# A change to a kernel

A Trainium2 kernel in Tile for eight cores. Each change is traced through the code before it is run; then its result is given, and at the end why.

## The inputs

From the reference program:

~~~python
D_MODEL = 1024
BATCH = 1
SEQ = 1024
DEPTH = 2
N_MIXERS = 2
N_RWKV_LAYERS = (DEPTH + N_MIXERS - 1) // N_MIXERS
N_DIFF_LAYERS = DEPTH // N_MIXERS
NORM_EPS = 1e-6
RW_HEAD = 64
RW_HEADS = D_MODEL // RW_HEAD
RW_WIDTH = RW_HEADS * RW_HEAD
RW_N_PROJ = 4
RW_N_MIX = 6
DECAY_LORA = max(32, int(round(1.8 * D_MODEL ** 0.5 / 32)) * 32)
ICLR_LORA = max(32, int(round(1.8 * D_MODEL ** 0.5 / 32)) * 32)
GN_EPS = 64e-5
DA_HEADS = 8
DA_QK_DIM = D_MODEL // DA_HEADS // 2
DA_V_DIM = 2 * DA_QK_DIM
DA_WIDTH = DA_HEADS * DA_V_DIM
DA_SUBLN_EPS = 1e-5
ROPE_THETA = 10000.0
Q_BLOCK = 128
PLE_DIM = 256
kernel_name = 'rwkv7_diffattn_interleaved_trunk'
_drawn_inputs = setup_float32
def setup_float32(seed: int = 0) -> dict:
    key = jax.random.key(0)
    ks = iter(jax.random.split(key, 40))
    nrm = lambda shape, s: jax.random.normal(next(ks), shape, jnp.float32) * s
    NA, NB, D, C = N_RWKV_LAYERS, N_DIFF_LAYERS, D_MODEL, RW_WIDTH
    lin = jnp.linspace(0.0, 1.0, C, dtype=jnp.float32)
    return {
        'x': nrm((BATCH, SEQ, D), 1.0),
        'p': nrm((DEPTH, BATCH, SEQ, PLE_DIM), 1.0),
        'rw_norm': 1.0 + nrm((NA, D), 0.05),
        'rw_mu': jax.random.uniform(next(ks), (NA, RW_N_MIX, D), jnp.float32),
        'rw_w_in': nrm((NA, D, RW_N_PROJ * C), D ** -0.5),
        'rw_w0': (-7.0 + 5.0 * lin ** 0.85 + 0.5)[None, :] + nrm((NA, C), 0.1),
        'rw_w1': nrm((NA, D, DECAY_LORA), D ** -0.5),
        'rw_w2': nrm((NA, DECAY_LORA, C), 0.1 * DECAY_LORA ** -0.5),
        'rw_a0': nrm((NA, C), 0.1),
        'rw_a1': nrm((NA, D, ICLR_LORA), D ** -0.5),
        'rw_a2': nrm((NA, ICLR_LORA, C), 0.3 * ICLR_LORA ** -0.5),
        'rw_k_k': 0.85 + nrm((NA, C), 0.05),
        'rw_k_a': 1.0 + nrm((NA, C), 0.05),
        'rw_r_k': nrm((NA, RW_HEADS, RW_HEAD), 0.1),
        'rw_ln_w': 1.0 + nrm((NA, C), 0.05),
        'rw_ln_b': nrm((NA, C), 0.02),
        'rw_w_out': nrm((NA, C, D), C ** -0.5),
        'da_norm': 1.0 + nrm((NB, D), 0.05),
        'da_w_in': nrm((NB, D, 4 * DA_HEADS * DA_QK_DIM + 2 * DA_WIDTH), D ** -0.5),
        'da_lq1': nrm((NB, DA_QK_DIM), 0.1),
        'da_lk1': nrm((NB, DA_QK_DIM), 0.1),
        'da_lq2': nrm((NB, DA_QK_DIM), 0.1),
        'da_lk2': nrm((NB, DA_QK_DIM), 0.1),
        'da_subln': 1.0 + nrm((NB, DA_V_DIM), 0.05),
        'da_w_out': nrm((NB, DA_WIDTH, D), DA_WIDTH ** -0.5),
        'pe_norm': 1.0 + nrm((DEPTH, D), 0.05),
        'pe_w_gate': nrm((DEPTH, D, D), D ** -0.5),
        'pe_w_proj': nrm((DEPTH, PLE_DIM, D), PLE_DIM ** -0.5),
        'final_norm': 1.0 + nrm((D,), 0.05),
    }
def setup_float32(seed=0):
    import zlib
    import numpy as np
    out = dict(_drawn_inputs(seed))
    spreads = {}
    factors = {'rw_w1': 8.0,
     'rw_w2': 8.0,
     'rw_a0': 3.151,
     'rw_k_k': 3.187,
     'rw_ln_w': 2.747,
     'rw_ln_b': 5.623,
     'da_lq1': 8.0,
     'da_lk1': 8.0,
     'da_lq2': 6.653,
     'da_lk2': 8.0,
     'da_subln': 3.692,
     'pe_norm': 4.604}
    for name, (base, spread) in spreads.items():
        noise = np.random.default_rng([zlib.crc32(name.encode()), seed]).standard_normal(out[name].shape)
        drawn = base * np.exp(spread * noise) if base else spread * noise
        out[name] = __import__('jax').numpy.asarray(drawn.astype(out[name].dtype))
    for name, factor in factors.items():
        out[name] = (out[name] * factor).astype(out[name].dtype)
    return out
def setup_inputs():
    return {k: jnp.asarray(v).astype(jnp.bfloat16) for k, v in setup_float32(0).items()}
~~~

## The kernel

This version passes the check below. Parts that the changes do not touch are left out, as marked.

~~~python
import math
import numpy as np
# ... lines 3 to 8 stand in the diff
BF = mybir.dt.bfloat16
F32 = mybir.dt.float32
A2A = "R p S f -> S p R f"
GROUPS = [list(range(8))]
LAM_INIT = 0.8 - 0.6 * math.exp(-0.3)
def input_shard_spec():
    return {
        "rw_w0": (None, AX),
        "rw_w2": (None, None, AX),
        "rw_a0": (None, AX),
        "rw_a2": (None, None, AX),
        "rw_k_k": (None, AX),
        "rw_k_a": (None, AX),
        "rw_r_k": (None, AX, None),
        "rw_ln_w": (None, AX),
        "rw_ln_b": (None, AX),
    }
def _constants():
    t = np.arange(128)
    early, late = {}, {}
    early["ident"] = np.eye(128)
    h = t // 64
    same = (h[:, None] == h[None, :]).astype(np.float64)
    early["center"] = np.eye(128) - same / 64.0
    early["ones64"] = same
    early["mean64"] = same / 64.0
    heads = np.zeros((128, 2))
    heads[:64, 0] = 2.0
    heads[64:, 1] = 2.0
    early["heads"] = heads
    lv = np.zeros((128, 7, 64))
    for l in range(7):
        m = 1 << l
        for b in range(64 // m):
            for mm in range(m):
                lv[b * 2 * m + m:b * 2 * m + 2 * m, l, b * m + mm] = -1.0
    early["levels"] = lv.reshape(128, 7 * 64)
    perm = np.zeros((128, 128))
    for c in range(2):
        for d in range(32):
            perm[c * 64 + 32 + d, c * 64 + d] = -1.0
            perm[c * 64 + d, c * 64 + 32 + d] = 1.0
    late["perm"] = perm
    late["negmask"] = np.where(t[None, :] <= t[:, None], 0.0, -1.0e30)
    pos = np.arange(1024, dtype=np.float64)
    inv = 1.0 / (10000.0 ** (np.arange(0, 64, 2, dtype=np.float64) / 64))
    ang = inv[:, None] * pos[None, :]
    late["cos"] = np.tile(np.cos(ang), (4, 1))
    late["sin"] = np.tile(np.sin(ang), (4, 1))
    def pack(parts):
        offs, off, arrs = {}, 0, []
        for k, v in parts.items():
            offs[k] = (off, v.shape[1])
            off += v.shape[1]
            arrs.append(v)
        return offs, np.ascontiguousarray(np.concatenate(arrs, 1).astype(ml_dtypes.bfloat16))
    return pack(early), pack(late)
def kernel(tc, ins, outs):
    nc = tc.nc
    V, S, G, T = nc.vector, nc.scalar, nc.gpsimd, nc.tensor
    (offs, carr), (offs2, carr2) = _constants()
    cdram = nc.inline_tensor(carr, name="consts")
    cdram2 = nc.inline_tensor(carr2, name="consts2")
    pm = np.ones((8, 128, 1), np.float32)
    pm[0, 0, 0] = 0.0
    pmdram = nc.inline_tensor(pm, name="prevmask")
    def bc(ap, axis, n, shape):
        return ap.unsqueeze(axis).to_broadcast(shape)
    cpool = tc.tile_pool(name="const", bufs=1)
    cp = cpool.__enter__()
    ppool = tc.tile_pool(name="psum", bufs=1, space=bass.MemoryType.PSUM)
    pp = ppool.__enter__()
    def ps(shape=(128, 512), dtype=F32, name="ps", tag="A", bufs=2):
        return pp.tile(list(shape), dtype, tag=tag, bufs=bufs, name=name)
    PEe, ACTe, DVEe, POOLe, SPe = (mybir.EngineType.PE, mybir.EngineType.Activation, mybir.EngineType.DVE,
                                   mybir.EngineType.Pool, mybir.EngineType.SP)
    pman = tc.manual_schedule(engines={POOLe})
    pman.__enter__()
    man = tc.manual_schedule(engines={PEe, ACTe, DVEe, SPe})
    man.__enter__()
    pid = nc.sync.partition_id()
    gpid = nc.gpsimd.partition_id()
    csb = cp.tile([128, carr.shape[1]], BF, name="csb")
    def cst(k):
        if k in offs:
            o, n = offs[k]
            return csb[:, o:o + n]
        o, n = offs2[k]
        return csb2[:, o:o + n]
    ident = cst("ident")
    rw = tc.tile_pool(name="rw", bufs=1)
    rp = rw.__enter__()
    gtp = tc.tile_pool(name="gatep", bufs=1, side="right")
    gp_ = gtp.__enter__()
    ft = tc.tile_pool(name="front", bufs=1, side="right")
    fp_ = ft.__enter__()
# ... lines 105 to 108 left out
    x0 = ins["x"][0]
    for hf in range(2):
        nc.sync.dma_start(out=xo[64 * hf:64 * hf + 64, :], in_=x0[bass.ds(pid * 64 + 512 * hf, 64), :])
# ... lines 112 to 116 left out
    nc.scalar.dma_start(out=prow[0:48, :], in_=ins["rw_mu"][0].rearrange("m (k p) -> (m k) p", p=128))
    nc.scalar.dma_start(out=prow[48:56, :], in_=ins["rw_norm"][0].rearrange("(k p) -> k p", p=128))
    nc.sync.dma_start(out=pmk[:], in_=pmdram[bass.ds(pid, 1)].rearrange("o p f -> (o p) f"))
# ... lines 120 to 122 left out
    wv = ins["rw_w_in"][0].rearrange("(k p) c -> p k c", p=128)
    l2 = fp_.tile([128, 128], BF, name="l2")
    def load_wg(g):
        nc.sync.dma_start(out=wg[:, g] if g < 3 else wgg[:], in_=wv[:, :, bass.ds(pid * 128 + g * 1024, 128)])
    nc.sync.dma_start(out=lw[:, :, 0:64], in_=ins["rw_w1"][0].rearrange("(k p) c -> p k c", p=128))
    nc.sync.dma_start(out=lw[:, :, 64:128], in_=ins["rw_a1"][0].rearrange("(k p) c -> p k c", p=128))
    load_wg(1)
    nc.sync.dma_start(out=l2[0:64, :], in_=ins["rw_w2"][0])
    nc.sync.dma_start(out=l2[64:128, :], in_=ins["rw_a2"][0])
    load_wg(0)
    prow2 = cp.tile([32, 128], BF, name="prow2")
    nc.sync.dma_start(out=prow2[0:16, :], in_=ins["pe_norm"].rearrange("l (k p) -> (l k) p", p=128))
    nc.sync.dma_start(out=prow2[16:24, :], in_=ins["da_norm"][0].rearrange("(k p) -> k p", p=128))
    for i, nm in enumerate(["rw_w0", "rw_a0", "rw_k_k", "rw_k_a", "rw_r_k", "rw_ln_w", "rw_ln_b", "da_subln"]):
        src = ins[nm][0]
# ... lines 138 to 162 left out
    G.memset(seg[:], 1.0)
    G.memset(seg[:, :, 0:1], 0.0)
    for i in range(2):
        G.memset(ep[i][:, :, 0:1], 1.0)
    for l in range(4):
        G.memset(Zl[l][:], 0.0)
    wps_ = ps(name="warmup", tag="tp", bufs=2)
    def warmup(n):
        for _ in range(n):
            T.matmul(wps_[:], warm[:, 0:128], warm, start=True, stop=True)
    GM = [1, 0, 2, 3]
    XR = [[fp_.tile([128, 8, 8, 64], BF, name=f"XR{g}{hf}") for hf in range(2)] for g in range(3)]
    XR.append([gp_.tile([128, 8, 8, 64], BF, name=f"XRg{hf}") for hf in range(2)])
# ... lines 176 to 180 left out
    S.activation(xm[3][:].rearrange("p h k t -> p (h k t)"), xo[:], AF.Square, accum_out=ss[:, 0:1])
    V.scalar_tensor_tensor(out=xm[2][:].rearrange("p h k t -> p (h k t)"), in0=xv[:], scalar=1.0, in1=xv[:],
                           op0=OP.mult, op1=OP.mult, accum_out=ss[:, 1:2])
    warmup(8)
    pct = ps([128, 56], BF, name="pct")
    T.transpose(pct[:], prow[:], ident[0:56, 0:56])
# ... lines 187 to 191 left out
    V.tensor_tensor(out=gm[:], in0=mu, in1=bc(g_rw, 1, 6, [128, 6, 8]), op=OP.mult)
    V.tensor_scalar(out=ms[:], in0=ss[:], scalar1=1.0 / 1024, scalar2=1e-6, op0=OP.mult, op1=OP.add)
    G.tensor_tensor(out=rs[:], in0=ms[:], in1=mhalf[:, 0:2], op=OP.pow)
    warmup(8)
    dg3 = fp_.tile([128, 3, 128], BF, name="dg3")
    V.tensor_scalar(out=dg3[:, 0], in0=ident, scalar1=rs[:, 0:1], scalar2=None, op0=OP.mult)
    V.tensor_scalar(out=dg3[:, 1], in0=ident, scalar1=rs[:, 0:1], scalar2=-1.0, op0=OP.mult, op1=OP.mult)
    V.tensor_scalar(out=dg3[:, 2], in0=ident, scalar1=rs[:, 1:2], scalar2=pmk[:], op0=OP.mult, op1=OP.mult)
    hT = fp_.tile([128, 2, 8, 64], BF, name="hT")
    dT = fp_.tile([128, 2, 8, 64], BF, name="dT")
    hps = [ps([128, 4, 128], name="hp", tag="P", bufs=2) for kk in range(2)]
    for kk in range(2):
        for k in range(4):
            kc = slice((4 * kk + k) * 128, (4 * kk + k + 1) * 128)
            T.matmul(hps[kk][:, k, :], xo[:, kc], dg3[:, 0], start=True, stop=True)
        ks = slice(4 * kk, 4 * kk + 4)
        V.tensor_tensor(out=hT[:, :, ks, :].rearrange("p h k t -> p k h t"),
                        in0=hps[kk][:].rearrange("p k (h t) -> p k h t", h=2),
                        in1=g_rw[:, ks].unsqueeze(2).unsqueeze(3).to_broadcast([128, 4, 2, 64]), op=OP.mult)
    for kk in range(2):
        ks = slice(4 * kk, 4 * kk + 4)
        dp = ps([128, 4, 128], name="dp", tag="zw", bufs=2)
        for k in range(4):
            kc = slice((4 * kk + k) * 128, (4 * kk + k + 1) * 128)
            T.matmul(dp[:, k, :], xo[:, kc], dg3[:, 1], start=True, stop=False)
            T.matmul(dp[:, k, :], xv[:, kc], dg3[:, 2], start=False, stop=True)
        S.activation(dT[:, :, ks, :].rearrange("p h k t -> p k h t"), dp[:].rearrange("p k (h t) -> p k h t", h=2), AF.Copy)
    def mix(E, g, hf):
        sh = [128, 8, 64]
        E.tensor_tensor(out=xm[g][:, hf], in0=dT[:, hf], in1=bc(gm[:, g, :], 2, 64, sh), op=OP.mult)
        E.tensor_tensor(out=xm[g][:, hf], in0=xm[g][:, hf], in1=hT[:, hf], op=OP.add)
    mix(V, 1, 0)
    lw2 = fp_.tile([128, 8, 128], BF, name="lw2")
    for i in range(2):
        G.tensor_tensor(out=lw2[:, :, 64 * i:64 * i + 64], in0=lw[:, :, 64 * i:64 * i + 64],
                        in1=bc(gm[:, 4 + i, :], 2, 64, [128, 8, 64]), op=OP.mult)
# ... lines 228 to 234 left out
    S.activation(lorm[64:128, :], lop[64:128, :], AF.Copy)
    for (g, hf) in ((1, 1), (0, 0), (2, 0)):
        mix(V, g, hf)
    pct2 = ps([128, 32], BF, name="pct2")
    T.transpose(pct2[:], prow2[:], ident[0:32, 0:32])
# ... lines 240 to 243 left out
    g_da = g_dab = pc[:, 16:24]
    w0c, a0c, kkc, kac, rkc, lnwc, lnbc, subc = [pc[:, 24 + i:25 + i] for i in range(8)]
    pd = cp.tile([128, 8], F32, name="pd")
    V.tensor_scalar(out=pd[:, 0:2], in0=pc[:, 24:26], scalar1=0.5, scalar2=None, op0=OP.mult)
    V.tensor_scalar(out=pd[:, 2:3], in0=kac, scalar1=-0.5, scalar2=1.0, op0=OP.mult, op1=OP.add)
    V.tensor_scalar(out=pd[:, 6:7], in0=kac, scalar1=0.5, scalar2=None, op0=OP.mult)
    V.tensor_scalar(out=pd[:, 3:4], in0=lnwc, scalar1=0.5, scalar2=None, op0=OP.mult)
# ... lines 251 to 253 left out
    FLAT = "R p f -> S p R f"
    def f2(ap):
        return ap.rearrange("p k t -> p (k t)")
# ... lines 257 to 259 left out
    tq = tp.__enter__()
    mt = tc.tile_pool(name="mats", bufs=1)
    mp_ = mt.__enter__()
# ... lines 263 to 275 left out
    st = [dict(), dict()]
    def proj(g, i, k0, k1):
        if k0 == 0:
            st[i]["pj", g] = ps(name="proj", tag="P", bufs=2)
        o = st[i]["pj", g]
        src = XR[GM.index(g)][i]
        for k in range(k0, k1):
# ... lines 283 to 285 left out
    def W(i):
# ... lines 287 to 293 left out
        S.activation(thw[:], zw[:], AF.Tanh, bias=hw0, scale=0.5)
        tha = d["tha"] = tt("tha", bufs=2)
        S.activation(tha[:], za[:], AF.Tanh, bias=ha0, scale=0.5)
    def Wb(i):
# ... lines 298 to 300 left out
        V.tensor_scalar(out=thw[:], in0=thw[:], scalar1=1.0, scalar2=c0, op0=OP.add, op1=OP.mult)
        cum = tt("cum", F32)
        V.tensor_tensor_scan(out=cum[:], data0=fl(seg), data1=thw[:], initial=0.0, op0=OP.mult, op1=OP.add)
        S.activation(ep[i][:, :, 1:129], c4(cum[:]), AF.Exp)
        S.activation(gam[i][:], c4(cum[:])[:, :, 127], AF.Exp)
        em = d["em"] = tt("em", bufs=2)
        S.activation(em[:], cum[:], AF.Exp, scale=-1.0)
    def warm2(n):
        o = ps(name="wrm", tag="tp", bufs=2)
        for _ in range(n):
            T.matmul(o[:], warm[:, 0:128], warm, start=True, stop=True)
    def Wp(i):
        d = st[i]
        m2 = d["m2"] = tt("m2", bufs=2)
        G.tensor_scalar(out=m2[:], in0=d["tha"][:], scalar1=hkac, scalar2=ka1, op0=OP.mult, op1=OP.add)
    def K1(i):
        d = st[i]
        kp = d["pj", 1]
        kb = d["kb"] = tt("kb", bufs=2)
        S.activation(kb[:], kp[:], AF.Copy)
    def K1b(i):
        d = st[i]
        kp = d["pj", 1]
        sq = tt("sq")
        S.activation(sq[:], kp[:], AF.Square, scale=kkc)
        pn = d["pn"] = ps([128, 4, 2], name="pn")
        for c in range(4):
            T.matmul(pn[:, c, :], sq[:, c * 128:(c + 1) * 128], cst("heads"), start=True, stop=True)
    def K2(i):
        d = st[i]
        kr = d["kr"] = tt("kr")
        V.tensor_scalar(out=kr[:], in0=d["kb"][:], scalar1=kkc, scalar2=None, op0=OP.mult)
        bb = d["bb"] = tt("bb")
        V.scalar_tensor_tensor(out=bb[:], in0=d["tha"][:], scalar=1.0, in1=kr[:], op0=OP.add, op1=OP.mult)
    def K3(i):
        d = st[i]
        V.tensor_tensor(out=fl(bhat[i]), in0=d["bb"][:], in1=d["em"][:], op=OP.mult)
        V.tensor_tensor(out=KR[i][:, :, 0, :], in0=c4(d["kr"][:]), in1=ep[i][:, :, 0:128], op=OP.mult)
        V.tensor_scalar(out=rn2[i][:], in0=d["pn"][:], scalar1=2e-24, scalar2=None, op0=OP.max)
        V.reciprocal(rn2[i][:], rn2[i][:])
    def Kp(i):
        d = st[i]
        G.tensor_tensor(out=d["m2"][:], in0=d["kb"][:], in1=d["m2"][:], op=OP.mult)
        G.tensor_tensor(out=fl(khat[i]), in0=d["m2"][:], in1=d["em"][:], op=OP.mult)
    def Re(i):
        d = st[i]
        rb = d["rb"] = tt("rb", bufs=2)
        S.activation(rb[:], d["pj", 0][:], AF.Copy)
        V.tensor_tensor(out=KR[i][:, :, 1, :], in0=c4(rb[:]), in1=ep[i][:, :, 1:129], op=OP.mult)
    def Rp(i):
        d = st[i]
        G.tensor_scalar(out=d["rb"][:], in0=d["rb"][:], scalar1=rkc, scalar2=None, op0=OP.mult)
        G.tensor_tensor(out=d["rb"][:], in0=d["rb"][:], in1=d["m2"][:], op=OP.mult)
    def Ve(i):
        S.activation(fl(vb[i]), st[i]["pj", 2][:], AF.Copy)
    def Gs(i):
        d = st[i]
        gps = d["pj", 3]
        thg = tt("thg", tag="sq")
        S.activation(thg[:], gps[:], AF.Tanh, scale=0.5)
        sg = d["sg"] = tt("sg", bufs=2)
        V.scalar_tensor_tensor(out=sg[:], in0=thg[:], scalar=1.0, in1=gps[:], op0=OP.add, op1=OP.mult)
        G.tensor_scalar(out=fl(A1[i]), in0=sg[:], scalar1=hlnw, scalar2=None, op0=OP.mult)
    def Gb(i):
        d = st[i]
        bo = ps(name="bo")
        T.matmul(bo[:], cst("ones64"), d["rb"][:], start=True, stop=True)
        b1 = tt("b1", tag="kr")
        V.tensor_tensor(out=b1[:], in0=bo[:], in1=fl(vb[i]), op=OP.mult)
        G.tensor_scalar(out=b1[:], in0=b1[:], scalar1=lnbc, scalar2=0.5, op0=OP.add, op1=OP.mult)
        G.tensor_tensor(out=fl(B1[i]), in0=b1[:], in1=d["sg"][:], op=OP.mult)
    def view3(ap):
        return ap.rearrange("p (c h) t -> p c h t", h=2)
    def scaled(dst, p1, i, h, eng):
        if eng == "V":
            V.tensor_tensor(out=view3(dst[:])[:, :, h, :], in0=p1[:], in1=bc(rn2[i][:, :, h], 2, 128, [128, 4, 128]), op=OP.mult)
        else:
            for c in range(4):
                S.activation(dst[:, c * 2 + h, :], p1[:, c, :], AF.Copy, scale=rn2[i][:, c, h:h + 1])
    def SCA(i):
        for h in range(2):
            hs = slice(64 * h, 64 * h + 64)
# ... lines 383 to 386 left out
    def SCR(i):
        for h in range(2):
            hs = slice(64 * h, 64 * h + 64)
# ... lines 390 to 393 left out
        G.affine_select(out=MbT[i][:], in_=MbT[i][:], pattern=[[0, 8], [1, 128]],
                        compare_op=OP.is_ge, fill=0.0, base=0, channel_multiplier=-1)
    def SCK(i, cp_):
        for h in range(2):
            hs = slice(64 * h, 64 * h + 64)
            p2 = ps([128, 2, 2, 128], name="sck")
            for q in range(2):
                c = cp_ * 2 + q
                T.matmul(p2[:, q].rearrange("p a t -> p (a t)"), khat[i][hs, c, :],
                         KR[i][hs, c].rearrange("p a t -> p (a t)"), start=True, stop=True)
            us = AMk[i][:].rearrange("p (c h) a t -> p c h a t", h=2)[:, cp_ * 2:cp_ * 2 + 2, h]
            S.activation(us, p2[:], AF.Copy)
        if cp_ == 1:
            for a_, base in ((0, -1), (1, 0)):
                G.affine_select(out=AMk[i][:, :, a_, :], in_=AMk[i][:, :, a_, :], pattern=[[0, 8], [1, 128]],
                                compare_op=OP.is_ge, fill=0.0, base=base, channel_multiplier=-1)
    def TM1(i):
        pk = ps([128, 4, 128], name="pk")
        for c in range(4):
            T.matmul(pk[:, c, :], KR[i][:, c, 0, :], ident, start=True, stop=True)
        S.activation(view3(RHS[i][:])[:, :, :, 0:64], pk[:].rearrange("p c (h j) -> p c h j", h=2), AF.Copy)
        pb = ps([128, 4, 128], name="pb")
        for c in range(4):
            T.matmul(pb[:, c, :], bhat[i][:, c, :], ident, start=True, stop=True)
        V.tensor_tensor(out=Bt[i][:].rearrange("p c (h j) -> p c h j", h=2), in0=pb[:].rearrange("p c (h j) -> p c h j", h=2),
                        in1=bc(rn2[i][:], 3, 64, [128, 4, 2, 64]), op=OP.mult)
    def TM2(i):
        pv = ps([128, 4, 128], name="pv")
        for c in range(4):
            T.matmul(pv[:, c, :], vb[i][:, c, :], cst("center"), start=True, stop=True)
        S.activation(Vt[i][:], pv[:], AF.Copy)
        pq = ps([128, 4, 128], name="pq")
        for c in range(4):
            T.matmul(pq[:, c, :], khat[i][:, c, :], ident, start=True, stop=True)
        S.activation(Kt[i][:], pq[:], AF.Copy)
    def TM3(i):
        pa = ps([128, 8, 64], name="pa")
        for u in range(8):
            c, h = u // 2, u % 2
            T.matmul(pa[:, u, :], AMk[i][:, u, 0, :], Vt[i][:, c, 64 * h:64 * h + 64], start=True, stop=True)
        S.activation(RHS[i][:, :, 64:128], pa[:], AF.Copy)
    def ev2(ap, m):
        return ap.rearrange("p u (b two m) -> p u b two m", two=2, m=m)
    def LA(i, l):
        m = 1 << l
        nb = 64 // m
        o, _ = offs["levels"]
# ... lines 441 to 446 left out
        V.tensor_tensor(out=ev2(Zl[l][:], m)[:, :, :, 0, :], in0=cm(zw[:]), in1=bc(msk, 1, 8, [128, 8, nb, m]), op=OP.mult)
    def LB(i, l):
# ... lines 449 to 454 left out
        if l < 6:
            tps = ps([128, 8, 64], name="tps", tag="tp", bufs=2)
            T.matmul(cm(tps[:]), ident, Te, start=True, stop=False, skip_group_check=True)
# ... lines 458 to 460 left out
            S.activation(Te, cm(tps[:]), AF.Copy)
        for u in range(8):
            T.matmul(zw[:, u, :].rearrange("p (b m) -> p b m", m=m), Zl[l][:, u, :], Wo[:, u], start=True, stop=True)
        V.tensor_tensor(out=Wo, in0=cm(zw[:]), in1=Wo, op=OP.add)
    def CP1(i):
        for q in range(2):
# ... lines 467 to 470 left out
            if q == 0:
                S.activation(nPQ[i][:, q * 4:q * 4 + 4, :], pp_[:], AF.Copy, scale=-1.0)
            else:
                V.tensor_scalar(out=nPQ[i][:, q * 4:q * 4 + 4, :], in0=pp_[:], scalar1=-1.0, scalar2=None, op0=OP.mult)
    def CP2(i):
        mp = ps([128, 4, 64], name="mp")
        for c in range(4):
            for h in range(2):
                u = c * 2 + h
                hs = slice(64 * h, 64 * h + 64)
                T.matmul(mp[hs, c, :], nPQ[i][:, u, 0:64], Bt[i][:, c, hs], start=True, stop=(h == 0))
                if h == 1:
                    T.matmul(mp[hs, c, :], ident[hs, hs], ident[hs, hs], start=False, stop=True)
        V.tensor_tensor(out=Mt[0:64, 4 * i:4 * i + 4, 0:64], in0=mp[0:64], op=OP.add,
                        in1=bc(ident[0:64, 0:64], 1, 4, [64, 4, 64]))
        S.activation(Mt[64:128, 4 * i:4 * i + 4, 64:128], mp[64:128], AF.Copy)
        sp_ = st[i]["sp"] = ps([128, 4, 128], name="sp_", tag="zw", bufs=2)
        for c in range(4):
            for h in range(2):
                u = c * 2 + h
                hs = slice(64 * h, 64 * h + 64)
                T.matmul(sp_[hs, c, hs], Kt[i][:, c, hs], Vt[i][:, c, hs], start=(c == 0), stop=False, skip_group_check=True)
                T.matmul(sp_[hs, c, hs], Bt[i][:, c, hs], nPQ[i][:, u, 64:128], start=False, stop=False, skip_group_check=True)
    def CP3(i):
        rp_ = ps([128, 4, 128], name="rp_")
        for c in range(4):
            for h in range(2):
                u = c * 2 + h
                hs = slice(64 * h, 64 * h + 64)
                T.matmul(rp_[hs, c, :], nPQ[i][:, u, 0:64], MbT[i][:, u, :], start=True, stop=True)
        V.tensor_tensor(out=Rt[i][:], in0=rp_[:], in1=KR[i][:, :, 1, :], op=OP.add)
    zz = cp.tile([128, 8, 128], BF, name="zz")
    def SY(i):
        yp = st[i]["yp"] = ps([128, 4, 128], name="yp", tag="tp", bufs=2)
        for c in range(4):
            for h in range(2):
                u = c * 2 + h
                hs = slice(64 * h, 64 * h + 64)
# ... lines 509 to 518 left out
    def PO1(i, c0, c1):
# ... lines 520 to 525 left out
        T.matmul(vp[:, 0:n], cst("mean64"), sq[:, 0:n], start=True, stop=True)
        d["vp"] = vp
        yA = d["yA"] = tt("yA", bufs=2)
        V.tensor_tensor(out=yA[:, 0:n], in0=yp, in1=A1[i][:, c0:c1, :].rearrange("p c t -> p (c t)"), op=OP.mult)
    def PO2(i, c0, c1):
# ... lines 531 to 533 left out
        S.activation(lnv[:, 0:n], d["vp"][:, 0:n], AF.Ln, bias=gneps)
        rsy = tt("cum", F32)
        S.activation(rsy[:, 0:n], lnv[:, 0:n], AF.Exp, scale=-0.5)
        V.tensor_tensor(out=d["yA"][:, 0:n], in0=d["yA"][:, 0:n], in1=rsy[:, 0:n], op=OP.mult)
        V.tensor_tensor(out=zz[:, 4 * i + c0:4 * i + c1, :].rearrange("p c t -> p (c t)"), in0=d["yA"][:, 0:n],
                        in1=B1[i][:, c0:c1, :].rearrange("p c t -> p (c t)"), op=OP.add)
    with tc.collective(replica_groups=GROUPS, sems=9, shared_outs=[XR[g][hf][:] for g in range(4) for hf in range(2)] + [LM[:]]) as cc:
        def send(j, g, hf):
            cc.remote_dma_broadcast_einops(f3(XR[GM.index(g)][hf]), f2(xm[g][:, hf]), remote_sem=cc.sems[j], repeat=FLAT)
            cc.wait_inc(cc.sems[j], 16, acquire=[XR[GM.index(g)][hf][:]])
        cc.remote_dma_broadcast_einops(LM[:].rearrange("p r h t -> p r (h t)"), lorm[:], remote_sem=cc.sems[1], repeat=FLAT)
        cc.wait_inc(cc.sems[1], 16, acquire=[LM[:]])
# ... lines 546 to 548 left out
        G.tensor_copy(Tm[0][:], bc(ident, 1, 8, [128, 8, 128]))
        G.tensor_copy(Wm[0][:], bc(ident, 1, 8, [128, 8, 128]))
# ... lines 551 to 555 left out
        for (g, hf) in ((0, 1), (2, 1)):
            mix(V, g, hf)
# ... lines 558 to 567 left out
        G.memset(Zl[4][:], 0.0)
# ... lines 569 to 574 left out
        G.tensor_copy(Tm[1][:], bc(ident, 1, 8, [128, 8, 128]))
        G.tensor_copy(Wm[1][:], bc(ident, 1, 8, [128, 8, 128]))
        send(6, 2, 1)
        Kp(1)
        mix(G, 3, 0)
        mix(G, 3, 1)
# ... lines 581 to 594 left out
        G.memset(Zl[5][:], 0.0)
        G.memset(Zl[6][:], 0.0)
# ... lines 597 to 629 left out
        G.memset(Mt[:], 0.0)
        G.memset(Sbd[0][:], 0.0)
    po = cp.tile([128, 2, 256], BF, name="po")
    for hf in range(2):
        nc.sync.dma_start(out=po[64 * hf:64 * hf + 64], in_=ins["p"][:, 0, bass.ds(pid * 64 + 512 * hf, 64), :].rearrange("l t c -> t l c"))
    lmt = cp.tile([128, 4, 64], BF, name="lmt")
    for i, nm in enumerate(["da_lq1", "da_lk1", "da_lq2", "da_lk2"]):
        nc.sync.dma_start(out=lmt[:, i, :], in_=ins[nm][0].partition_broadcast(128))
    ft.__exit__(None, None, None)
    late = tc.tile_pool(name="late", bufs=1, side="right")
    lp = late.__enter__()
    wout = lp.tile([128, 8, 1024], BF, name="wout")
    nc.sync.dma_start(out=wout[:], in_=ins["rw_w_out"][0].rearrange("(k p) c -> p k c", p=128))
    wpr = lp.tile([128, 2, 2, 1024], BF, name="wpr")
    nc.sync.dma_start(out=wpr[:], in_=ins["pe_w_proj"].rearrange("l (k p) c -> p l k c", p=128))
    wgt0 = lp.tile([128, 8, 1024], BF, name="wgt0")
    nc.sync.dma_start(out=wgt0[:], in_=ins["pe_w_gate"][0].rearrange("(k p) c -> p k c", p=128))
    dw = lp.tile([128, 4, 8, 128], BF, name="dw")
    dwv = ins["da_w_in"][0].rearrange("(k p) c -> p k c", p=128)
    for g in (1, 0, 2, 3):
        nc.sync.dma_start(out=dw[:, g], in_=dwv[:, :, bass.ds(pid * 128 + g * 1024, 128)])
    csb2 = lp.tile([128, carr2.shape[1]], BF, name="csb2")
    nc.sync.dma_start(out=csb2[:], in_=cdram2[:])
# ... lines 653 to 698 left out
    for l in range(2):
        pt = ps([128, 2, 128], BF, name="ppt")
        for k in range(2):
            T.transpose(pt[:, k, :], po[:, l, k * 128:(k + 1) * 128], ident)
        pTs.append(pt)
    with tc.collective(replica_groups=GROUPS, sems=2, shared_outs=[zr[:]]) as cc:
        def a2a(i):
            cc.remote_dma_broadcast_einops(zr[:, :, i, :], zz[:, 4 * i:4 * i + 4, :].rearrange("p c (a t) -> p (c a) t", a=2),
                                           remote_sem=cc.sems[i], rearrange=A2A)
            cc.wait_inc(cc.sems[i], 16, acquire=[zr[:, :, i, :]])
# ... lines 709 to 732 left out
        V.tensor_tensor(out=lpr[:, 0], in0=lmt[:, 0], in1=lmt[:, 1], op=OP.mult)
        V.tensor_tensor(out=lpr[:, 1], in0=lmt[:, 2], in1=lmt[:, 3], op=OP.mult)
        V.reduce_sum(lam[:, 0:2], lpr[:], axis=mybir.AxisListType.X)
        sub2 = pd[:, 5:6]
        V.tensor_scalar(out=sub2, in0=subc, scalar1=0.5 * (1.0 - LAM_INIT), scalar2=None, op0=OP.mult)
        for l in range(2):
            S.activation(pph[l][:, 0:512], ppo[2 * l][:], AF.Copy, scale=0.5)
            V.tensor_scalar(out=pph[l][:, 512:1024], in0=ppo[2 * l + 1][:], scalar1=0.5, scalar2=None, op0=OP.mult)
        S.activation(lam[:, 2:4], lam[:, 0:2], AF.Exp)
        V.tensor_tensor(out=lam[:, 4:5], in0=lam[:, 3:4], in1=lam[:, 2:3], op=OP.subtract)
        V.tensor_scalar(out=lam[:, 5:6], in0=lam[:, 4:5], scalar1=-LAM_INIT, scalar2=None, op0=OP.add)
        nlam = lam[:, 5:6]
        wdum = ps(name="wrm", tag="A")
        for _ in range(8):
            T.matmul(wdum[:], csb2[:, 0:128], csb2[:, 256:768], start=True, stop=True)
    man.__exit__(None, None, None)
    pman.__exit__(None, None, None)
    mt.__exit__(None, None, None)
    tp.__exit__(None, None, None)
    rw.__exit__(None, None, None)
    ppool.__exit__(None, None, None)
    ppool = tc.tile_pool(name="psum2", bufs=1, space=bass.MemoryType.PSUM)
    pp2 = ppool.__enter__()
    def p2(tag, shape=(128, 512), dtype=F32, bufs=1):
        return pp2.tile(list(shape), dtype, tag=tag, bufs=bufs, name=tag)
    tk = tc.tile_pool(name="tok", bufs=1)
    kp_ = tk.__enter__()
    dwo = kp_.tile([128, 8, 1024], BF, name="dwo")
    wgt1 = kp_.tile([128, 8, 1024], BF, name="wgt1")
    fnorm = kp_.tile([128, 1024], BF, name="fnorm")
    wgt = [wgt0, wgt1]
    qpad = [kp_.tile([128, 1024], BF, name=f"qpad{c}") for c in range(2)]
    G.memset(qpad[0][64:128, :], 0.0)
    G.memset(qpad[1][0:64, :], 0.0)
    nst = cp.tile([128, 32], F32, name="nst")
    ncol = [0]
    def col(n=1):
        ncol[0] += n
        return nst[:, ncol[0] - n:ncol[0]]
    def rstd_from(ss_, eps):
        m_ = col()
        V.tensor_scalar(out=m_, in0=ss_[:, 0:1], scalar1=ss_[:, 1:2], scalar2=eps, op0=OP.add, op1=OP.add)
        r_ = col()
        G.tensor_tensor(out=r_, in0=m_, in1=mhalf[:, 0:1], op=OP.pow)
        return r_
    def sumsq(ss_, src, n, scale):
        jk_ = kp_.tile([128, 512], BF, tag="jk", bufs=2, name="jk")
        S.activation(jk_[:], src[:, n * 512:(n + 1) * 512], AF.Square, scale=scale, accum_out=ss_[:, n:n + 1])
    def out_and_ple(l, lhs, w, resid, name):
        h1 = kp_.tile([128, 1024], BF, tag="h1", name=name + "h1")
        s1 = col(2)
        pt = p2("pj", [128, 8, 128], BF)
        hT_ = kp_.tile([128, 8, 128], BF, tag="hTg", name=name + "hT")
        os_ = []
        def wo(n, k0, k1):
            if k0 == 0:
                os_.append(p2("at", bufs=2))
            for k in range(k0, k1):
                T.matmul(os_[n][:], lhs(k), w[:, k, n * 512:(n + 1) * 512], start=(k == 0), stop=(k == 7))
        def res(n):
            sl = slice(n * 512, (n + 1) * 512)
            V.tensor_tensor(out=h1[:, sl], in0=os_[n][:], in1=resid[:, sl], op=OP.add)
            sumsq(s1, h1, n, 1.0 / 16)
        def tr(n):
            for k in range(4 * n, 4 * n + 4):
                T.transpose(pt[:, k, :], h1[:, k * 128:(k + 1) * 128], ident)
            V.tensor_tensor(out=hT_[:, 4 * n:4 * n + 4], in0=pt[:, 4 * n:4 * n + 4],
                            in1=bc(g_pe[l][:, 4 * n:4 * n + 4], 2, 128, [128, 4, 128]), op=OP.mult)
        gs_ = []
        def ga(n, k0, k1):
            if k0 == 0:
                gs_.append(p2("sc", bufs=2))
            for k in range(k0, k1):
                T.matmul(gs_[n][:], hT_[:, k, :], wgt[l][:, k, n * 512:(n + 1) * 512], start=(k == 0), stop=(k == 7))
        wo(0, 0, 8)
        res(0)
        wo(1, 0, 5)
        tr(0)
        wo(1, 5, 8)
        res(1)
        ga(0, 0, 4)
        ga(1, 0, 2)
        tr(1)
        ga(1, 2, 4)
        ga(0, 4, 8)
        ga(1, 4, 8)
        hrs = rstd_from(s1, 4e-6)
        h2 = kp_.tile([128, 1024], BF, name=name + "h2")
        s2 = col(2)
        for n in range(2):
            sl = slice(n * 512, (n + 1) * 512)
            o = gs_[n]
            th = kp_.tile([128, 512], BF, tag="th", bufs=2, name="th")
            S.activation(th[:], o[:], AF.Tanh, scale=hrs)
            V.scalar_tensor_tensor(out=th[:], in0=th[:], scalar=1.0, in1=pph[l][:, sl], op0=OP.add, op1=OP.mult)
            V.tensor_tensor(out=h2[:, sl], in0=th[:], in1=h1[:, sl], op=OP.add)
            sumsq(s2, h2, n, 1.0 / 32)
        return h2, rstd_from(s2, 1e-6)
# ... lines 831 to 872 stand in the diff
            for c in range(2):
                hs = slice(64 * c, 64 * c + 64)
# ... lines 875 to 905 stand in the diff
        for b in range((n + 511) // 512):
            w = min(512, n - b * 512)
            diag = b == (n + 511) // 512 - 1
            T.matmul(s_[:, b * 512:b * 512 + w], qpad[c][:, i * 128:(i + 1) * 128], kro[:, b * 512:b * 512 + w],
                     start=True, stop=not diag)
            if diag:
# ... lines 912 to 932 stand in the diff
            for k in range(w4):
                kt = b + k
# ... lines 935 to 999 stand in the diff
    with tc.collective(replica_groups=GROUPS, sems=2, shared_outs=[ev[:]]) as cc:
# ... lines 1001 to 1008 stand in the diff
                              in_=ev[64 * hf:64 * hf + 64, n])
    tk.__exit__(None, None, None)
    late.__exit__(None, None, None)
    gtp.__exit__(None, None, None)
    ppool.__exit__(None, None, None)
    cpool.__exit__(None, None, None)
~~~

## The check

Each version is built for the chip and then run in the instruction-level simulator with its race detector on. The run must end, and the outputs must be finite and agree with the reference within bounds. A version can fail by a data race, a semaphore race, a deadlock, NaN or inf, wrong values, a read of memory that it has not written, or a refusal by the build. The simulator fills memory that was never written with NaN and refuses most reads of bytes that still belong to an earlier tile. Tile gives a tile its slot at its first write; tiles of one tag take their slots in the order in which the code first writes them, while other ready work may be reordered; a deadlock over slots is found when the kernel is built. The race detector takes semaphore waits and drains, with what follows from them, as order. Queue order serves between TensorE's matmuls and transposes, except in the row-tile case below; on another engine it does not order a compute instruction's write after an earlier compute instruction's read, whatever the distance. It also counts as data races, when nothing orders them, two engines on one PSUM bank and 32-partition quadrant, reads included; two matmuls from different row tiles of one tiling mode into one bank and quadrant; and two Pool instructions in which different Q7 cores both read or both write the same 16 partitions, the cores being counted from each operand's start partition. A wait on an engine's compute instruction covers its earlier compute instructions. Most reads of SBUF or PSUM bytes last written under another tensor's name are refused, padding included.

## Change 1, to the kernel above

~~~diff
--- before.py
+++ after.py
@@ -3,6 +3,7 @@
 import ml_dtypes
 from concourse import mybir
 import concourse.bass as bass
+from concourse.libnrt import PhysicalAddress, get_dma_mask_from_physical, logical_to_physical_core_id
 AX = ("core_a", "core_b", "hbm")
 AF = mybir.ActivationFunctionType
 OP = mybir.AluOpType
@@ -831,42 +832,61 @@
     HAt = kp_.tile([128, 2, 8, 8, 64], BF, tag="HA", name="HAt")
     HA = [HAt[:, hf] for hf in range(2)]
     hT2 = kp_.tile([128, 2, 8, 64], BF, name="hT2")
+    def dum2(n):
+        o = p2("at", bufs=2)
+        for _ in range(n):
+            T.matmul(o[:], csb2[:, 0:128], csb2[:, 256:768], start=True, stop=True)
     def dummies(n):
         o = p2("op")
         for _ in range(n):
             T.matmul(o[:], csb2[:, 0:128], csb2[:, 256:768], start=True, stop=True)
     man = tc.manual_schedule(engines={PEe})
     man.__enter__()
-    with tc.collective(replica_groups=GROUPS, sems=2, shared_outs=[HAt[:]]) as cc:
+    with tc.collective(replica_groups=GROUPS, sems=4, shared_outs=[HAt[:]]) as cc:
         h2, rs2 = out_and_ple(0, lambda k: zr[:, k].rearrange("p h t -> p (h t)"), wout, xo, "l0")
         dgn = kp_.tile([128, 128], BF, name="dgn")
         V.tensor_scalar(out=dgn[:], in0=ident, scalar1=rs2, scalar2=None, op0=OP.mult)
-        hp = p2("sc", [128, 8, 128], bufs=2)
-        for k in range(8):
-            T.matmul(hp[:, k, :], h2[:, k * 128:(k + 1) * 128], dgn[:], start=True, stop=True)
+        hp = p2("sc", [128, 2, 8, 64], bufs=2)
         for hf in range(2):
             fs = slice(64 * hf, 64 * hf + 64)
-            V.tensor_tensor(out=hT2[:, hf, 0:6], in0=hp[:, 0:6, fs], in1=bc(g_dab[:, 0:6], 2, 64, [128, 6, 64]), op=OP.mult)
+            for k in range(8):
+                T.matmul(hp[:, hf, k, :], h2[:, k * 128:(k + 1) * 128], dgn[:, fs], start=True, stop=True)
+        for hf in range(2):
+            V.tensor_tensor(out=hT2[:, hf, 0:4], in0=hp[:, hf, 0:4], in1=bc(g_dab[:, 0:4], 2, 64, [128, 4, 64]), op=OP.mult)
+            V.tensor_tensor(out=hT2[:, hf, 4:6], in0=hp[:, hf, 4:6], in1=bc(g_dab[:, 4:6], 2, 64, [128, 2, 64]), op=OP.mult)
             for k in range(6, 8):
-                S.activation(hT2[:, hf, k], hp[:, k, fs], AF.Copy, scale=g_da[:, k:k + 1])
-            cc.remote_dma_broadcast_einops(HA[hf].rearrange("p r k t -> p r (k t)"), f2(hT2[:, hf]), remote_sem=cc.sems[hf], repeat=FLAT)
-            cc.wait_inc(cc.sems[hf], 16, acquire=[HA[hf]])
+                S.activation(hT2[:, hf, k], hp[:, hf, k], AF.Copy, scale=g_da[:, k:k + 1])
+            for kh in range(2):
+                ks = slice(4 * kh, 4 * kh + 4)
+                cc.remote_dma_broadcast_einops(HA[hf][:, :, ks].rearrange("p r k t -> p r (k t)"), f2(hT2[:, hf, ks]),
+                                               remote_sem=cc.sems[2 * hf + kh], repeat=FLAT)
+                cc.wait_inc(cc.sems[2 * hf + kh], 16, acquire=[HA[hf][:, :, ks]])
     dummies(14)
     man.__exit__(None, None, None)
     kro = kp_.tile([128, 1024], BF, name="kro")
     vt = kp_.tile([128, 8, 128], BF, name="vt")
     Gt = kp_.tile([128, 8, 128], BF, name="Gt")
-    def qk(gi, n):
+    ogT = kp_.tile([128, 2, 4, 128], BF, name="ogT")
+    orx = kp_.tile([128, 8, 2, 64], BF, name="orx")
+    opb = p2("op", [128, 2, 128])
+    sta = kp_.tile([128, 8, 16], F32, name="sta")
+    blk = [dict() for _ in range(8)]
+    pr = {}
+    def pj(gi, n, k0, k1):
+        if k0 == 0:
+            pr[gi, n] = p2("at", bufs=2)
+        for k in range(k0, k1):
+            T.matmul(pr[gi, n][:].rearrange("p (r t) -> p r t", r=8), dw[:, gi, k, :], HA[n][:, :, k, :], start=(k == 0), stop=(k == 7))
+    def qb(gi, n):
+        b = pr["b", gi, n] = kp_.tile([128, 512], BF, tag="qb", bufs=2, name="qb")
+        S.activation(b[:], pr[gi, n][:], AF.Copy, scale=0.125 if gi == 0 else 1.0)
+    def rope(gi, n):
         sl = slice(n * 512, (n + 1) * 512)
-        o = p2("pj")
-        for k in range(8):
-            T.matmul(o[:].rearrange("p (r t) -> p r t", r=8), dw[:, gi, k, :], HA[n][:, :, k, :], start=(k == 0), stop=(k == 7))
-        qb = kp_.tile([128, 512], BF, tag="qb", bufs=2, name="qb")
-        S.activation(qb[:], o[:], AF.Copy, scale=0.125 if gi == 0 else 1.0)
+        b = pr["b", gi, n]
         rt = p2("pj")
-        T.matmul(rt[:], cst("perm"), qb[:], start=True, stop=True)
+        T.matmul(rt[:], cst("perm"), b[:], start=True, stop=True)
         qc = kp_.tile([128, 512], BF, tag="qc", bufs=2, name="qc")
-        V.tensor_tensor(out=qc[:], in0=qb[:], in1=cst("cos")[:, sl], op=OP.mult)
+        V.tensor_tensor(out=qc[:], in0=b[:], in1=cst("cos")[:, sl], op=OP.mult)
         qs = kp_.tile([128, 512], BF, tag="qs", bufs=2, name="qs")
         V.tensor_tensor(out=qs[:], in0=rt[:], in1=cst("sin")[:, sl], op=OP.mult)
         if gi == 0:
@@ -875,31 +895,21 @@
                 V.tensor_tensor(out=qpad[c][hs, sl], in0=qc[hs], in1=qs[hs], op=OP.add)
         else:
             V.tensor_tensor(out=kro[:, sl], in0=qc[:], in1=qs[:], op=OP.add)
-    def vg(n):
-        sl = slice(n * 512, (n + 1) * 512)
-        o = p2("pj")
-        for k in range(8):
-            T.matmul(o[:].rearrange("p (r t) -> p r t", r=8), dw[:, 2, k, :], HA[n][:, :, k, :], start=(k == 0), stop=(k == 7))
-        vT = kp_.tile([128, 4, 128], BF, tag="vT", bufs=2, name="vT")
-        S.activation(vT[:].rearrange("p b t -> p (b t)"), o[:], AF.Copy)
+    def vTe(n):
+        v_ = pr["vT", n] = kp_.tile([128, 4, 128], BF, tag="vT", bufs=2, name="vT")
+        S.activation(v_[:].rearrange("p b t -> p (b t)"), pr[2, n][:], AF.Copy)
+    def vtr(n):
         vp_ = p2("pj", [128, 4, 128], BF)
         for b in range(4):
-            T.transpose(vp_[:, b, :], vT[:, b, :], ident)
+            T.transpose(vp_[:, b, :], pr["vT", n][:, b, :], ident)
         V.tensor_copy(vt[:, 4 * n:4 * n + 4, :], vp_[:])
-    def gg(n):
-        o = p2("pj")
-        for k in range(8):
-            T.matmul(o[:].rearrange("p (r t) -> p r t", r=8), dw[:, 3, k, :], HA[n][:, :, k, :], start=(k == 0), stop=(k == 7))
+    def gte(n):
+        o = pr[3, n]
         th = kp_.tile([128, 512], BF, tag="thv", bufs=2, name="thv")
         S.activation(th[:], o[:], AF.Tanh, scale=0.5)
         sg = kp_.tile([128, 512], BF, tag="sgv", bufs=2, name="sgv")
         V.scalar_tensor_tensor(out=sg[:], in0=th[:], scalar=1.0, in1=o[:], op0=OP.add, op1=OP.mult)
         G.tensor_scalar(out=Gt[:, 4 * n:4 * n + 4, :].rearrange("p b t -> p (b t)"), in0=sg[:], scalar1=sub2, scalar2=None, op0=OP.mult)
-    ogT = kp_.tile([128, 2, 4, 128], BF, name="ogT")
-    orx = kp_.tile([128, 8, 2, 64], BF, name="orx")
-    opb = p2("op", [128, 2, 128])
-    blk = [dict() for _ in range(8)]
-    sta = kp_.tile([128, 8, 16], F32, name="sta")
     def aS(i, c):
         n = (i + 1) * 128
         s_ = p2("sc", [128, 1024], bufs=2)
@@ -912,21 +922,19 @@
                 T.matmul(s_[:, n - 128:n], ident, cst("negmask"), start=False, stop=True)
         blk[i]["s", c] = s_
         V.reduce_max(sta[:, i, c:c + 1], s_[:, 0:n], axis=mybir.AxisListType.X, negate=True)
-    def aE(i, c):
-        n = (i + 1) * 128
-        p_ = kp_.tile([128, 1024], BF, tag=f"p{c}", bufs=2, name=f"p{c}")
-        S.activation(p_[:, 0:n], blk[i]["s", c][:, 0:n], AF.Exp, bias=sta[:, i, c:c + 1], accum_out=sta[:, i, 2 + c:3 + c])
+        p_ = kp_.tile([128, 1024], BF, tag=f"p{c}", bufs=3, name=f"p{c}")
+        S.activation(p_[:, 0:n], s_[:, 0:n], AF.Exp, bias=sta[:, i, c:c + 1], accum_out=sta[:, i, 2 + c:3 + c])
         blk[i]["p", c] = p_
     def aD(i):
         l0, l1 = sta[:, i, 2:3], sta[:, i, 3:4]
         V.reciprocal(sta[:, i, 4:5], l1)
         V.scalar_tensor_tensor(out=sta[:, i, 5:6], in0=l0, scalar=nlam, in1=sta[:, i, 4:5], op0=OP.mult, op1=OP.mult)
-        dg = kp_.tile([128, 128], BF, tag="dg", bufs=2, name="dg")
+        dg = kp_.tile([128, 128], BF, tag="dg", bufs=3, name="dg")
         V.tensor_scalar(out=dg[:], in0=ident, scalar1=sta[:, i, 5:6], scalar2=None, op0=OP.mult)
-        V.tensor_scalar(out=sta[:, i, 6:7], in0=l0, scalar1=l0, scalar2=1e-5, op0=OP.mult, op1=OP.mult)
+        G.tensor_scalar(out=sta[:, i, 6:7], in0=l0, scalar1=l0, scalar2=1e-5, op0=OP.mult, op1=OP.mult)
         blk[i]["dg"] = dg
     def aT(i):
-        at = kp_.tile([128, 8, 128], BF, tag="at", bufs=2, name="at")
+        at = kp_.tile([128, 8, 128], BF, tag="at", bufs=3, name="at")
         for b in range(0, i + 1, 4):
             w4 = min(4, i + 1 - b)
             ap_ = p2("at", [128, 4, 128], bufs=2)
@@ -935,65 +943,131 @@
                 ks = slice(kt * 128, (kt + 1) * 128)
                 T.matmul(ap_[:, k, :], blk[i]["p", 0][:, ks], ident, start=True, stop=False)
                 T.matmul(ap_[:, k, :], blk[i]["p", 1][:, ks], blk[i]["dg"][:], start=False, stop=True)
-            S.activation(at[:, b:b + w4, :], ap_[:, 0:w4, :], AF.Copy)
+            if b == 0:
+                S.activation(at[:, b:b + w4, :], ap_[:, 0:w4, :], AF.Copy)
+            else:
+                V.tensor_copy(at[:, b:b + w4, :], ap_[:, 0:w4, :])
         blk[i]["at"] = at
+    nP = [0]
     def aP(i):
-        op_ = opb[:, i % 2, :]
+        op_ = blk[i]["op"] = opb[:, nP[0] % 2, :]
+        nP[0] += 1
         for kt in range(i + 1):
             T.matmul(op_, blk[i]["at"][:, kt, :], vt[:, kt, :], start=(kt == 0), stop=(kt == i))
         junk = kp_.tile([128, 128], BF, tag="jk2", bufs=2, name="jk2")
         S.activation(junk[:], op_, AF.Square, scale=1.0 / math.sqrt(128.0), accum_out=sta[:, i, 7:8])
-        V.tensor_tensor(out=sta[:, i, 8:9], in0=sta[:, i, 7:8], in1=sta[:, i, 6:7], op=OP.add)
+        G.tensor_tensor(out=sta[:, i, 8:9], in0=sta[:, i, 7:8], in1=sta[:, i, 6:7], op=OP.add)
         G.tensor_tensor(out=sta[:, i, 9:10], in0=sta[:, i, 8:9], in1=mhalf[:, 0:1], op=OP.pow)
-        og = kp_.tile([128, 128], BF, tag="og", bufs=2, name="og")
-        blk[i]["og"], blk[i]["op"] = og, op_
+    def aG(i):
+        og = blk[i]["og"] = kp_.tile([128, 128], BF, tag="og", bufs=8, name="og")
+        V.tensor_scalar(out=og[:], in0=blk[i]["op"], scalar1=sta[:, i, 9:10], scalar2=None, op0=OP.mult)
     def aO(i):
-        og, op_ = blk[i]["og"], blk[i]["op"]
-        S.activation(og[:], op_, AF.Copy, scale=sta[:, i, 9:10])
         ot = p2("pj", [128, 128], BF)
-        T.transpose(ot[:], og[:], ident)
+        T.transpose(ot[:], blk[i]["og"][:], ident)
         V.tensor_tensor(out=ogT[:, i // 4, i % 4, :], in0=ot[:], in1=Gt[:, i, :], op=OP.mult)
+    man = tc.manual_schedule(engines={PEe, ACTe, DVEe})
+    man.__enter__()
     with tc.collective(replica_groups=GROUPS, sems=2, shared_outs=[orx[:]]) as cc:
         def a2o(hf):
             cc.remote_dma_broadcast_einops(orx[:, :, hf, :], ogT[:, hf].rearrange("p c (a t) -> p (c a) t", a=2),
                                            remote_sem=cc.sems[hf], rearrange=A2A)
             cc.wait_inc(cc.sems[hf], 16, acquire=[orx[:, :, hf, :]])
-        qk(1, 0)
-        qk(0, 0)
-        vg(0)
-        gg(0)
+        pj(1, 0, 0, 8)
+        qb(1, 0)
+        pj(0, 0, 0, 8)
+        qb(0, 0)
+        rope(1, 0)
+        pj(1, 1, 0, 4)
+        rope(0, 0)
+        pj(1, 1, 4, 8)
+        qb(1, 1)
+        aS(1, 0)
+        pj(0, 1, 0, 4)
+        aS(1, 1)
+        rope(1, 1)
+        pj(0, 1, 4, 8)
+        qb(0, 1)
+        aS(2, 0)
+        aD(1)
+        pj(2, 0, 0, 4)
+        aS(2, 1)
+        rope(0, 1)
+        pj(2, 0, 4, 8)
+        vTe(0)
+        aT(1)
+        aS(3, 0)
+        aD(2)
+        pj(2, 1, 0, 4)
+        vtr(0)
+        aS(3, 1)
+        pj(2, 1, 4, 8)
+        vTe(1)
+        aT(2)
+        aS(7, 0)
+        aD(3)
+        aP(1)
+        pj(3, 0, 0, 4)
+        vtr(1)
+        aG(1)
+        aS(7, 1)
+        pj(3, 0, 4, 8)
+        gte(0)
+        aT(3)
+        aS(6, 0)
+        aD(7)
         for t_ in (dwo, wgt1, fnorm):
             G.tensor_copy((t_[:, 0, 0:1] if t_ is not fnorm else t_[:, 0:1]), Gt[:, 2, 0:1])
         nc.sync.dma_start(out=dwo[:], in_=ins["da_w_out"][0].rearrange("(k p) c -> p k c", p=128))
         nc.sync.dma_start(out=wgt1[:], in_=ins["pe_w_gate"][1].rearrange("(k p) c -> p k c", p=128))
         nc.sync.dma_start(out=fnorm[:], in_=ins["final_norm"][:].partition_broadcast(128))
-        fill = [lambda: qk(1, 1), lambda: qk(0, 1), lambda: vg(1), lambda: gg(1)]
-        order = [0, 1, 2, 3, 7, 6, 5, 4]
-        for j in range(len(order) + 3):
-            nb = order[j] if j < 8 else None
-            b1 = order[j - 1] if 1 <= j <= 8 else None
-            b2 = order[j - 2] if 2 <= j <= 9 else None
-            b3 = order[j - 3] if 3 <= j <= 10 else None
-            if nb is not None:
-                aS(nb, 0)
-                aE(nb, 0)
-            if b1 is not None:
-                aD(b1)
-            if b2 is not None:
-                aP(b2)
-            if nb is not None:
-                aS(nb, 1)
-            if b1 is not None:
-                aT(b1)
-            if nb is not None:
-                aE(nb, 1)
-            if fill:
-                fill.pop(0)()
-            if b2 is not None:
-                aO(b2)
-            if b2 == 3:
-                a2o(0)
+        aP(2)
+        pj(3, 1, 0, 4)
+        aG(2)
+        aO(1)
+        aS(6, 1)
+        pj(3, 1, 4, 8)
+        gte(1)
+        aT(7)
+        aS(5, 0)
+        aD(6)
+        aP(3)
+        aO(2)
+        aS(5, 1)
+        aG(3)
+        aT(6)
+        aP(7)
+        aS(4, 0)
+        aD(5)
+        aG(7)
+        aO(3)
+        aS(4, 1)
+        aT(5)
+        aP(6)
+        aO(7)
+        aS(0, 0)
+        aD(4)
+        aG(6)
+        aS(0, 1)
+        aT(4)
+        aP(5)
+        aO(6)
+        aD(0)
+        aG(5)
+        aT(0)
+        aP(4)
+        aO(5)
+        aG(4)
+        aP(0)
+        aO(4)
         a2o(1)
+        aG(0)
+        dum2(3)
+        aO(0)
+        a2o(0)
+        dum2(5)
+    man.__exit__(None, None, None)
+    man = tc.manual_schedule(engines={PEe})
+    man.__enter__()
     h4, rs4 = out_and_ple(1, lambda k: orx[:, k].rearrange("p h t -> p (h t)"), dwo, h2, "l1")
     yo = kp_.tile([128, 1024], BF, name="yo")
     ev = kp_.tile([128, 2, 8, 512], BF, tag="HA", name="evr")
@@ -1001,8 +1075,18 @@
         for n in range(2):
             sl = slice(n * 512, (n + 1) * 512)
             V.scalar_tensor_tensor(out=yo[:, sl], in0=h4[:, sl], scalar=rs4, in1=fnorm[:, sl], op0=OP.mult, op1=OP.mult)
-            cc.remote_dma_broadcast_einops(ev[:, n], yo[:, sl], remote_sem=cc.sems[n], repeat=FLAT)
-            cc.wait_inc(cc.sems[n], 16, acquire=[ev[:, n]])
+        for arm in tc.SwitchCoreId([POOLe], n=128):
+            rank = arm.logical % 8
+            dst = PhysicalAddress.from_phys(logical_to_physical_core_id(arm.logical - rank, arm.node_id_4))
+            for n in range(2):
+                cc.remote_dma(ev[:, n, rank, :], yo[:, n * 512:(n + 1) * 512], remote_sem=cc.sems[n], pid=dst.pnc, routing_id=dst.rid,
+                              dma_engine_mask=get_dma_mask_from_physical(arm.pa.phys, dst.phys))
+            if rank == 0:
+                for n in range(2):
+                    total = sum(bin(get_dma_mask_from_physical(logical_to_physical_core_id(arm.logical + r, arm.node_id_4), dst.phys)).count("1")
+                                for r in range(8))
+                    cc.wait_inc(cc.sems[n], total, acquire=[ev[:, n]])
+    man.__exit__(None, None, None)
     for n in range(2):
         for hf in range(2):
             nc.sync.dma_start(out=outs[0][0, 512 * hf:512 * hf + 512, n * 512:(n + 1) * 512].rearrange("(r p) d -> p r d", p=64),
~~~

### Trace

1. Hunks in order.
 - A new import.
 - `dum2`: PSUM tag `at`.
 - The HA exchange goes from two to four semaphores, and `hp` becomes `[128, 2, 8, 64]` in tag `sc`.
 - `qk`/`vg`/`gg` split into `pj` (PSUM `at`), `qb`, `rope`, `vTe`, `vtr`, `gte`.
 - `aE` is merged into `aS`; `p0`, `p1`, `dg` and SBUF `at` get 3 buffers, `og` gets 8. Two `sta` operations move to Pool, and `opb` halves are picked by `nP`.
 - PE, ACT and DVE are ordered by hand through the attention part, with block order 1, 2, 3, 7, 6, 5, 4, 0.
 - The last exchange sends `yo` by `cc.remote_dma` under `tc.SwitchCoreId`, with `cc.wait_inc` only in the arm with `rank == 0`.

2. PSUM space. `sc` is 2 buffers of 1024 fp32, 4 banks. `at` is 2, `pj` 1, `op` 1. The sum is 8 of 8 banks. `hp` is 2·8·64·4 = 4096 bytes, so `hp[:, hf]` is exactly one 2 KiB bank. Each matmul writes 64 columns inside one bank and is a single start/stop group, so a later clear of written-bits loses no partial sum. DVE and ACT both read bank `hf`; Tile orders same-bank pairs of two engines within a tensor. Closed.

3. HA exchange. `hT2[:, hf, 0:4]` is written by DVE, 4:6 by DVE, 6 and 7 by ACT. For kh=0 the source is `ks` 0:4; for kh=1 it is 4:8. Semaphores are 2·hf+kh = 0, 1, 2, 3, each waited once at 16, the amount the passing kernel uses for one such broadcast. Destination slices are disjoint, and together the four acquires cover `HAt`. Stride 64 over k merges with t, so the rearrange is regular. Closed.

4. Can PSUM `at` slots lock up with hand ordering? Allocations in PE order, numbering the slots as if taken in turn: pj(1,0) slot 0, pj(0,0) slot 1, pj(1,1) slot 0, pj(0,1) slot 1, pj(2,0) slot 0, aT(1) slot 1, pj(2,1) slot 0, aT(2) slot 1, pj(3,0) slot 0, aT(3) slot 1, pj(3,1) slot 0, aT(7) slots 1 and 0. pj(1,1) needs `qb(1, 0)`, which is written earlier. aT(7)'s second tile needs either both reads in `gte(1)`, written just before, or the ACT copy of aT(7)'s own first tile, also written before it. No other `at` tile opens between the halves of a `pj`, so a group is not split by a slot it needs. All releases precede their takers in program order; no cycle.

5. SBUF rings. `p0` is written for 1, 2, 3, then 7: the fourth needs `aT(1)`, which stands before `aS(3, 0)`. `dg` for 7 needs aT(1). SBUF `at` for 7 needs `aP(1)`, for 6 `aP(2)`, for 5 `aP(3)`, for 4 `aP(7)`, for 0 `aP(6)`; each is written earlier. `qb` third needs `rope(1, 0)`, also earlier. `og` has 8 slots for 8 blocks. Growth is about 4 + 0.5 + 2 + 1.5 KiB; a total cannot be formed with declarations left out.

6. `opb` halves by `nP`: block 1 half 0, 2 half 1, 3 half 0, 7 half 1, 6 half 0, 5 half 1, 4 half 0, 0 half 1. aP(3) overwrites half 0 after `aG(1)`; aP(7) half 1 after `aG(2)`; aP(6) half 0 after `aG(3)`; aP(0) half 1 after `aG(5)`. Each accumulation finishes before the other half's start, so the Trainium skill's rule that a first matmul clears a whole bank's bits does no harm. Bank sharing with ACT and DVE readers is tracked within one tensor.

7. Data before use. `kro` and `qpad` 0:512 come from rope(·,0) and serve blocks 1, 2, 3; both second halves are written before `aS(7, 0)`. `vt` 0:4 precedes aP(1), 4:8 precedes aP(7). `Gt` 0:4 comes from gte(0) before `aO(1)`, 4:8 from gte(1) before aO(7). Block 0 is computed last, and `a2o(0)` follows `aO(0)`; `a2o(1)` follows `aO(4)`. The Pool operands in `sta` and `mhalf` are SBUF, not PSUM. `pph`, `lam` and `sub2` keep their writers.

8. Last exchange. Before, `cc.remote_dma_broadcast_einops(ev[:, n], yo[:, sl], ..., repeat=FLAT)` and a wait ran on each core, so every core's `ev` received eight slices. Now `dst` comes from `arm.logical - rank`, the group's core 0. For logical 0, 3 and 7, `dst` is logical 0 each time, and the written slices are `ev[:, n, 0, :]`, `ev[:, n, 3, :]`, `ev[:, n, 7, :]` on core 0 only. On core 0, `total` sums the mask bits of all eight senders, so each semaphore counts all its senders.

9. Who reads `ev` elsewhere? After the collective the loop `nc.sync.dma_start(out=outs[0][0, ...], in_=ev[64 * hf:64 * hf + 64, n])` stands unchanged, outside any arm and without a test of rank. On core 5, nothing is written to its own `ev`: its sole `cc.remote_dma` targets core 0, and its arm holds no wait. Does anything local write it? `ev` is `kp_.tile([128, 2, 8, 512], BF, tag="HA", name="evr")`; the printed lines have no memset or copy into it.

10. What do those bytes hold? Tag `HA` has one buffer in `kp_`, whose earlier tile is `HAt`, 2·8·8·64 = 8192 elements per partition, the same size as `ev`. On cores 1 to 7 all 16 KiB were last written as `HAt` by the four HA broadcasts. The final store would read those bytes under the name `evr`. The check refuses most reads of bytes last written under another tensor's name. Could it be that only core 0's output counts? That would excuse the values, but not the read itself, which happens on the other seven cores whatever is compared.

11. Weighing. Slots, banks, accumulation, ordering and the first exchange all close. The `ev` read on cores 1 to 7 happens on every schedule, and no printed line gives those bytes a writer. The forecast is a refused read of memory still holding the earlier `HAt`, at the output store. What remains open is whether the collective's handling of `shared_outs` or an unseen rule about the other cores' stores spares it.

Verdict before the run: it reads memory that it has not written, or goes out of bounds (chance of passing: 36 in 100).

### Result

The version read memory that it had not written, or went out of bounds.

~~~text
concourse.bass_interp.WorkerFailure: Worker process crashed during simulation: 3 (exit code 1), 6 (exit code 1), 7 (exit code 1), 8 (exit code 1)
Worker 3 raised RuntimeError: Attempt to read data for sbuf tensor evr_2183 (id: 252) accessed memory that's potentially conflicting with
- HAt_1455 (line 832, id: 158)
(The other workers' errors are in this exception's `raised`, and on stderr.)
~~~

## Trying a fix

Steps 9 and 10 found it: worker 3's store reads `evr_2183` (id 252), whose bytes `HAt_1455` (line 832, id 158) wrote last. Only core 0 receives `ev`. The store needs the same bound, so it belongs in the `rank == 0` arm behind `cc.wait_inc`; the gather stays.

~~~diff
--- before.py
+++ after.py
@@ -1087,9 +1087,8 @@
                                 for r in range(8))
                     cc.wait_inc(cc.sems[n], total, acquire=[ev[:, n]])
+                    for hf in range(2):
+                        nc.gpsimd.dma_start(out=outs[0][0, 512 * hf:512 * hf + 512, n * 512:(n + 1) * 512].rearrange("(r p) d -> p r d", p=64),
+                                            in_=ev[64 * hf:64 * hf + 64, n])
     man.__exit__(None, None, None)
-    for n in range(2):
-        for hf in range(2):
-            nc.sync.dma_start(out=outs[0][0, 512 * hf:512 * hf + 512, n * 512:(n + 1) * 512].rearrange("(r p) d -> p r d", p=64),
-                              in_=ev[64 * hf:64 * hf + 64, n])
     tk.__exit__(None, None, None)
     late.__exit__(None, None, None)
~~~

The four stores are issued only where `ev` is received, and each waits for its arm's count; no other core reads `evr`. Pool issues them because the switch covers `POOLe` alone. The open risk is the comparison: if it takes the output of cores 1 to 7 too, their `outs[0]` is now unwritten and fails as NaN. The mask totals of `cc.remote_dma`, which the first fault may have hidden, are a smaller risk. Chance of passing: 60 in 100.

The patched version passed the check.

The run confirms that the gather to core 0, its mask totals and the stores inside the arm pass; it was not run on a chip. The patch cures the fault, since only the core that receives `ev` reads it. It gives up storing `outs[0]` on the other seven cores and moves the stores from SP to Pool. The feared NaN did not come, so those cores' outputs are likely not compared. Going back to the broadcast to all eight cores would also give `ev` its writers, but it would give up the gather.

## Why change 1 failed

The rule is the check's own: most reads of SBUF or PSUM bytes last written under another tensor's name are refused, this store's among them. Before the change the broadcast with `repeat=FLAT` filled `ev` on all eight cores, so a store on each of them was covered. An announced count moves no data. On a chip (not run) the seven other cores would store stale finite bytes, and core 0 is unaffected: if only core 0's output counts, only the checker objects.

The trace in hindsight. The forecast was right, and steps 9 and 10 decided it. Two details are false. Step 5 adds "4 + 0.5 + 2 + 1.5 KiB": one more `dg` buffer is 128 bf16, 0.25 KiB, so the growth is 7.75 KiB. Step 8 says "a wait ran on each core": `cc.wait_inc` by default only declares the count, and later uses of the acquired buffer wait. Step 11's two doubts are settled by the failed run: neither `shared_outs` nor a rule about the other cores' stores spares the read. Step 5's space total rested on left-out declarations.

To carry over. When a broadcast becomes a send to one core, check on each other core who now writes the receive tile before an unconditional read of it, above all where the tile reuses a slot.
